# A change to a kernel

A Trainium2 kernel in Tile for eight cores. Each change is traced through the code before it is run; then its result is given, and at the end why.

## The inputs

From the reference program:

~~~python
D_MODEL = 2048
BATCH = 1
SEQ = 256
DEPTH = 1
HEAD_DIM = 128
ATTN_GROUPS = ((128, 1), (512, 4), (2048, 16))
N_GROUPS = 3
ATTN_HEADS_PER_GROUP = 8
ATTN_QKV_WIDTH = N_GROUPS * ATTN_HEADS_PER_GROUP * HEAD_DIM
ATTN_OUT_WIDTH = ATTN_HEADS_PER_GROUP * HEAD_DIM
HGRN_HEADS = 8
HGRN_KEY_DIM = 128
HGRN_VAL_DIM = 128
HGRN_WIDTH = HGRN_HEADS * HGRN_KEY_DIM
HGRN_CHUNK = 64
ROPE_THETA = 10000.0
NORM_EPS = 1e-6
D_FF = -(-8 * D_MODEL // (3 * 256)) * 256
IN_COLS = 3 * ATTN_QKV_WIDTH + 4 * HGRN_WIDTH + 2 * D_MODEL
kernel_name = "hybrid_dilated_attn_hgrn2_gated_block"
_drawn_inputs = setup_float32
def setup_float32(seed: int = 0) -> dict:
    key = jax.random.key(0)
    ks = jax.random.split(key, 16)
    f32 = jnp.float32
    def w(k, shape, fan_in):
        return jax.random.normal(k, shape, f32) * (fan_in ** -0.5)
    def gain(k, shape):
        return 1.0 + 0.02 * jax.random.normal(k, shape, f32)
    return {
        "x": jax.random.normal(ks[0], (BATCH, SEQ, D_MODEL), f32),
        "w_in": w(ks[1], (DEPTH, D_MODEL, IN_COLS), D_MODEL),
        "w_attn_branch": w(ks[2], (DEPTH, ATTN_OUT_WIDTH, D_MODEL), ATTN_OUT_WIDTH),
        "w_hgrn_branch": w(ks[3], (DEPTH, HGRN_HEADS * HGRN_VAL_DIM, D_MODEL), HGRN_HEADS * HGRN_VAL_DIM),
        "w_mix_out": w(ks[4], (DEPTH, D_MODEL, D_MODEL), D_MODEL),
        "hgrn_lower_bounds": 0.1 * jax.random.normal(ks[5], (DEPTH + 1, HGRN_WIDTH), f32),
        "hgrn_norm_gain": gain(ks[6], (DEPTH, HGRN_HEADS * HGRN_VAL_DIM)),
        "norm_mix_pre": gain(ks[7], (DEPTH, D_MODEL)),
        "norm_mix_post": gain(ks[8], (DEPTH, D_MODEL)),
        "w_ffn_gate_up": w(ks[9], (DEPTH, D_MODEL, 2 * D_FF), D_MODEL),
        "w_ffn_down": w(ks[10], (DEPTH, D_FF, D_MODEL), D_FF),
        "norm_ffn_pre": gain(ks[11], (DEPTH, D_MODEL)),
        "norm_ffn_post": gain(ks[12], (DEPTH, D_MODEL)),
    }
def setup_float32(seed=0):
    import zlib
    import numpy as np
    out = dict(_drawn_inputs(seed))
    spreads = {}
    factors = {'hgrn_lower_bounds': 5.505,
     'hgrn_norm_gain': 3.56,
     'norm_mix_post': 3.467,
     'norm_ffn_pre': 3.494,
     'norm_ffn_post': 5.042}
    for name, (base, spread) in spreads.items():
        noise = np.random.default_rng([zlib.crc32(name.encode()), seed]).standard_normal(out[name].shape)
        drawn = base * np.exp(spread * noise) if base else spread * noise
        out[name] = __import__('jax').numpy.asarray(drawn.astype(out[name].dtype))
    for name, factor in factors.items():
        out[name] = (out[name] * factor).astype(out[name].dtype)
    return out
def setup_inputs():
    return {k: jnp.asarray(v).astype(jnp.bfloat16) for k, v in setup_float32(0).items()}
~~~

## The kernel

This version passes the check below.

~~~python
import contextlib
import numpy as np
import ml_dtypes
import concourse.bass as bass
from concourse.kernels.custom_comms.operand import DstId, remote_transfer
from concourse.kernels.custom_comms.subchip_allgather import plan
from concourse.libnrt import PhysicalAddress
from concourse import mybir
BF = mybir.dt.bfloat16
F32 = mybir.dt.float32
AF = mybir.ActivationFunctionType
ALU = mybir.AluOpType
AX = mybir.AxisListType
GROUPS = [list(range(8))]
ALL = ("core_a", "core_b", "hbm")
EPS = 1e-6
NEG = -1e30
CHUNK_HALVES = (1, 2, 4, 8, 16, 32, 64, 128)
def input_shard_spec():
    return {
        "w_attn_branch": (None, None, ALL),
        "w_hgrn_branch": (None, None, ALL),
        "w_mix_out": (None, None, ALL),
        "w_ffn_down": (None, None, ALL),
        "hgrn_lower_bounds": (None, ALL),
        "hgrn_norm_gain": (None, ALL),
        "norm_mix_post": (None, ALL),
        "norm_ffn_pre": (None, ALL),
        "norm_ffn_post": (None, ALL),
    }
def constants():
    bf = ml_dtypes.bfloat16
    perm = np.zeros((128, 128), np.float32)
    for m in range(64):
        perm[m + 64, m] = -1.0
        perm[m, m + 64] = 1.0
    inv = 10000.0 ** (-np.arange(0, 128, 2, dtype=np.float32) / 128)
    ang = np.arange(256, dtype=np.float32)[None, :] * inv[:, None]
    cos = np.concatenate([np.cos(ang), np.cos(ang)], 0)
    sin = np.concatenate([np.sin(ang), np.sin(ang)], 0)
    rest = np.concatenate([perm, cos, sin], 1).astype(bf)
    return rest
def kernel(tc, ins, outs):
    nc = tc.nc
    V, S, G, T, SP = nc.vector, nc.scalar, nc.gpsimd, nc.tensor, nc.sync
    rest_np = constants()
    rest_d = nc.inline_tensor(rest_np, name="c_rest")
    half_np = np.zeros((2, 128), np.float32)
    half_np[0, :64] = 1.0
    half_np[1, 64:] = 1.0
    half_d = nc.inline_tensor(half_np, name="c_half")
    out = outs[0].flatten_outer_dims() if hasattr(outs[0], "flatten_outer_dims") else outs[0][0]
    w_in = ins["w_in"]
    ET = mybir.EngineType
    with contextlib.ExitStack() as es:
        es.enter_context(tc.manual_schedule(engines={ET.PE, ET.Activation, ET.DVE, ET.Pool, ET.SP}))
        P = es.enter_context(tc.sbuf_pool(name="keep", bufs=1))
        W = es.enter_context(tc.sbuf_pool(name="wts", bufs=1))
        PS = es.enter_context(tc.psum_pool(name="ps", bufs=1))
        def sb(shape, dt, name, **k):
            return P.tile(shape, dt, name=name, **k)
        AO = 102400
        XO = AO + 8192
        DO = XO + 8192
        def tp(shape, dt, name):
            n = mybir.dt.size(dt)
            for d in shape[1:]:
                n *= d
            if n > 1024:
                return P.tile(shape, dt, name=name, tag="t2k", bufs=3)
            return P.tile(shape, dt, name=name, tag="t1k" if n > 512 else "t512", bufs=5)
        nps = [0]
        def psum(shape=(128, 512), tag="mm", bufs=3):
            nps[0] += 1
            return PS.tile(list(shape), F32, name=f"ps{nps[0]}", tag=tag, bufs=bufs)
        ones_bf = sb([128, 128], BF, "ones_bf")
        V.memset(ones_bf[:], 1.0)
        ones_w = sb([128, 256], BF, "ones_w")
        V.memset(ones_w[:], 1.0)
        ones_f = sb([128, 256], F32, "ones_f")
        V.memset(ones_f[:], 1.0)
        eps = sb([128, 1], F32, "eps")
        V.memset(eps[:], EPS)
        mhalf = sb([128, 2], F32, "mhalf")
        V.memset(mhalf[:], -0.5)
        I32 = mybir.dt.int32
        ident = sb([128, 128], BF, "ident")
        G.memset(ident[:], 0.0)
        G.affine_select(out=ident[:], in_=ident[:], pattern=[[-1, 128]], compare_op=ALU.not_equal, fill=1.0, base=0, channel_multiplier=1)
        idx = W.tile([128, 3, 128], I32, name="idx", offset=86016)
        G.iota(idx[:, 0, :], pattern=[[1, 128]], base=0, channel_multiplier=0)
        G.iota(idx[:, 1, :], pattern=[[0, 128]], base=0, channel_multiplier=1)
        G.iota(idx[:, 2, :], pattern=[[-1, 128]], base=128, channel_multiplier=1)
        fidx = W.tile([128, 4, 128], F32, name="fidx", offset=87552)
        V.tensor_tensor(idx[:, 0, :], idx[:, 0, :], idx[:, 1, :], op=ALU.bitwise_xor)
        V.tensor_copy(fidx[:, 0, :], idx[:, 0, :])
        V.tensor_copy(fidx[:, 1, :], idx[:, 2, :])
        V.tensor_scalar(fidx[:, 2, :], fidx[:, 1, :], 128.0, None, op0=ALU.is_lt)
        V.tensor_tensor(fidx[:, 2, :], fidx[:, 2, :], fidx[:, 0, :], op=ALU.mult)
        lev = sb([128, 8, 128], BF, "lev")
        masks = sb([128, 6, 128], BF, "masks")
        G.memset(masks[:], 0.0)
        G.affine_select(out=masks[:, 0, :], in_=masks[:, 0, :], pattern=[[1, 128]], compare_op=ALU.is_ge, fill=NEG, base=0, channel_multiplier=-1)
        G.affine_select(out=masks[:, 1, :], in_=masks[:, 1, :], pattern=[[-1, 128]], compare_op=ALU.is_ge, fill=NEG, base=0, channel_multiplier=1)
        x_t = [W.tile([128, 2048], BF, name=f"x{h}", offset=XO + 4096 * h) for h in range(2)]
        xin = ins["x"]
        def xload(q, c, h):
            q.dma_start(out=x_t[h][:, c * 1024:(c + 1) * 1024], in_=xin[0, h * 128:(h + 1) * 128, c * 1024:(c + 1) * 1024])
        vec = sb([16, 128], BF, "vec")
        xload(SP, 0, 0)
        xload(SP, 0, 1)
        S.dma_start(out=vec[:], in_=ins["norm_mix_pre"][0, :].rearrange("(k p) -> k p", p=128))
        xload(S, 1, 0)
        xload(S, 1, 1)
        gpost = sb([1, 2, 256], BF, "gpost")
        vec2 = sb([5, 128], BF, "vec2")
        G.dma_start(out=vec2[0:2, :], in_=ins["hgrn_lower_bounds"][:, :])
        G.dma_start(out=vec2[2:3, :], in_=ins["hgrn_norm_gain"][:, :])
        G.dma_start(out=vec2[3:5, :], in_=ins["norm_ffn_pre"][0, :].rearrange("(k p) -> k p", p=128))
        G.dma_start(out=gpost[:, 0, :], in_=ins["norm_mix_post"][:, :])
        G.dma_start(out=gpost[:, 1, :], in_=ins["norm_ffn_post"][:, :])
        G.tensor_copy(lev[:, 7, :], ident[:])
        pid = SP.partition_id()
        rest = sb([128, rest_np.shape[1]], BF, "rest")
        o = 0
        perm = rest[:, o:o + 128]; o += 128
        cos = rest[:, o:o + 256]; o += 256
        sin = rest[:, o:o + 256]
        ws = {}
        woff = [0]
        pending = []
        depth = [3]
        def wdma(dst, src):
            ins_ = SP.dma_start(out=dst, in_=src)
            if len(pending) >= depth[0]:
                tc.add_manual_dep(ins_.ins, pending[-depth[0]].ins.name, mybir.DependencyInfo(mybir.DependencyClass.Sync, mybir.DependencyReason.DATA), reason="pace")
            pending.append(ins_)
        def wload(name, col, n):
            t = W.tile([128, 16, n], BF, name="w_" + name, offset=woff[0])
            woff[0] += 32 * n
            for k0, k1 in ((0, 5), (5, 10), (10, 16)):
                wdma(t[:, k0:k1, :], w_in[0, k0 * 128:k1 * 128, bass.ds(col, n)].rearrange("(k p) c -> p k c", p=128))
            ws[name] = t
        A = 9216
        odd = pid % 2
        hb = pid * 128
        pb = (pid // 2) * 256
        wload("fq", pb + (A + 1024) - odd * 1024, 256)
        wload("iv", pb + (A + 2048) - odd * (A + 2048 - 6144), 256)
        wload("g", hb + (A + 3072), 128)
        wload("qk0", pb + odd * 3072, 256)
        wload("qk1", pb + odd * 3072 + 1024, 256)
        wdma(rest[:], rest_d[:, :])
        half = sb([128, 1], F32, "half")
        SP.dma_start(out=half[:], in_=half_d[bass.ds(odd, 1), :].rearrange("o p -> p o"))
        wload("qk2", pb + odd * 3072 + 2048, 256)
        wload("vv", pb + odd * 1024 + 7168, 256)
        gb = pid * 256
        wload("gr", gb + (A + 6144), 256)
        wload("ga", gb + (A + 4096), 256)
        def sload(name, src, nk):
            t = W.tile([128, nk, 256], BF, name="w_" + name, offset=woff[0])
            woff[0] += nk * 512
            for k0 in range(0, nk, 4):
                wdma(t[:, k0:k0 + 4, :], src[k0 * 128:(k0 + 4) * 128, :].rearrange("(k p) c -> p k c", p=128))
            ws[name] = t
        sload("hb", ins["w_hgrn_branch"][0], 8)
        sload("ab", ins["w_attn_branch"][0], 8)
        sload("mix", ins["w_mix_out"][0], 16)
        xo = sb([128, 2, 256], BF, "xo")
        wgu = ins["w_ffn_gate_up"]
        fb = pid * 704
        guA = W.tile([128, 2, 16, 320], BF, name="guA", offset=0)
        guB = [W.tile([128, 16, 384], BF, name=f"guB{i}", offset=o_) for i, o_ in enumerate((20480, 86016))]
        gu_pieces = []
        for dst, c0 in ((guA[:, 0], 0), (guA[:, 1], 5632), (guB[0], 320), (guB[1], 5632 + 320)):
            for k0 in range(0, 16, 2):
                gu_pieces.append((dst, c0, k0))
        def gu_load(pieces):
            for dst, c0, k0 in pieces:
                wdma(dst[:, k0:k0 + 2, :], wgu[0, k0 * 128:(k0 + 2) * 128, bass.ds(fb + c0, dst.shape[-1])].rearrange("(k p) c -> p k c", p=128))
        depth[0] = 4
        gu_load(gu_pieces[:16])
        ra_all = sb([128, 2, 8, 256], BF, "ra_all")
        r_all = ra_all[:, 0].rearrange("p r (t c) -> p (r t c)", t=2).rearrange("p (t r c) -> p t r c", t=2, r=8)
        a_all = ra_all[:, 1].rearrange("p r (t c) -> p (r t c)", t=2).rearrange("p (t r c) -> p t r c", t=2, r=8)
        y_all = sb([128, 2, 2, 8, 128], BF, "y_all")
        cols = {n: sb([128, 8], F32, "cols_" + n) for n in ("z0", "z1", "h0", "h1")}
        q_all = sb([128, 2, 8, 2], F32, "q_all")
        fq = sb([128, 2, 256], BF, "fq")
        iv = sb([128, 2, 2, 128], BF, "iv")
        v12 = [sb([128, 2, 128], BF, f"v12_{t}") for t in range(2)]
        raws = [sb([128, 2, 256], BF, f"raw{g}") for g in range(2)]
        raw2 = [sb([128, 2, 128], BF, f"raw2_{t}") for t in range(2)]
        nsem = [0]
        block = [None]
        def rstd(dst, sums, inv):
            V.tensor_scalar(dst, sums, inv, EPS, op0=ALU.mult, op1=ALU.add)
            G.tensor_tensor(dst, dst, mhalf[:, 0:dst.shape[-1]], op=ALU.pow)
        def enter(landing, n):
            if block[0]:
                block[0].close()
            block[0] = contextlib.ExitStack()
            nsem[0] = 0
            return block[0].enter_context(tc.collective(replica_groups=GROUPS, sems=n, shared_outs=[t[:] for t in landing]))
        cc = enter([fq, iv, *v12, *raws, raw2[0]], 8)
        passed = cc.remote_sem_update_broadcast(cc.sems[7])
        passed_inc = passed.ins.remote_sem_inc()
        def swap(dst, src):
            s = cc.sems[nsem[0]]
            nsem[0] += 1
            for arm in tc.SwitchCoreId([mybir.EngineType.Pool], n=128):
                me = plan(2, 0)[arm.pa.phys]
                moves = []
                for hd, wr in enumerate(me.writes):
                    pa = PhysicalAddress.from_phys(wr.dst)
                    moves.append(remote_transfer(dst_ids=[DstId(rid=pa.rid, pnc=pa.pnc)], dma_engine_mask=wr.engines, remote_sem=s.sem, src=src[:, hd], dst=dst[:, me.rank]))
                cc.remote_dma_fused(moves)
            cc.wait_inc(s, 16, acquire=[dst])
        def gather(dst, src, pattern="R p f -> S p R f"):
            s = cc.sems[nsem[0]]
            nsem[0] += 1
            inc = cc.remote_dma_broadcast_einops(dst, src, remote_sem=s, repeat=pattern)
            cc.wait_inc(s, inc, acquire=[dst])
        def mm(shape=(128, 512)):
            return psum(shape)
        def sc_(shape=(128, 512)):
            return psum(shape, tag="sc")
        def keep_warm(n):
            warm = PS.tile([128, 1024], F32, name=f"warm{nps[0]}", tag="big", bufs=1)
            nps[0] += 1
            for i in range(n):
                T.matmul(warm[:, 0:256], lhsT=ones_bf[:], rhs=ones_w[:], start=True, stop=True)
        part = sb([128, 2, 3], F32, "part")
        V.memset(part[:, 0, 2:3], 0.0)
        sqj2 = W.tile([128, 2, 2048], BF, name="sqj", offset=DO)
        def v_square(h, i, c0, c1):
            V.tensor_tensor_reduce(out=sqj2[:, h, c0:c1], in0=x_t[h][:, c0:c1], in1=x_t[h][:, c0:c1], op0=ALU.mult, op1=ALU.add, scale=1.0, scalar=0.0, accum_out=part[:, h, i:i + 1])
        def a_square(h, i, c0, c1):
            S.activation(sqj2[:, h, c0:c1], x_t[h][:, c0:c1], AF.Square, accum_out=part[:, h, i:i + 1])
        v_square(0, 0, 0, 1024)
        keep_warm(14)
        warm_act = sb([128, 1], F32, "warm_act")
        S.activation(warm_act[:], ones_f[:, 0:1], AF.Exp)
        pv = PS.tile([128, 16], BF, name="pv", tag="mm", bufs=3)
        T.transpose(pv[:], vec[:], ident[0:16, 0:16])
        vt = sb([128, 24], F32, "vt")
        V.tensor_copy(vt[:, 0:16], pv[:])
        aT = W.tile([128, 16, 256], BF, name="aT", offset=AO)
        for kp in range(8):
            p = sc_() if kp % 2 else mm()
            for kk in range(2):
                for h in range(2):
                    k = kp * 2 + kk
                    T.matmul(p[:, kk * 256 + h * 128: kk * 256 + h * 128 + 128], lhsT=x_t[h][:, k * 128:(k + 1) * 128], rhs=ident[:], start=True, stop=True)
            for kk in range(2):
                k = kp * 2 + kk
                if kp % 2 == 0:
                    V.tensor_scalar(aT[:, k, :], p[:, kk * 256:kk * 256 + 256], vt[:, k:k + 1], None, op0=ALU.mult)
                else:
                    S.activation(aT[:, k, :], p[:, kk * 256:kk * 256 + 256], AF.Copy, scale=vt[:, k:k + 1])
        v_square(0, 1, 1024, 2048)
        v_square(1, 2, 512, 1024)
        a_square(1, 0, 0, 512)
        a_square(1, 1, 1024, 2048)
        ssq = sb([128, 2], F32, "ssq")
        V.tensor_reduce(ssq[:], part[:], axis=AX.X, op=ALU.add)
        r0 = sb([128, 2], F32, "r0")
        rstd(r0[:], ssq[:], 1.0 / 2048)
        dg0 = tp([128, 2, 128], F32, "dg0")
        for h in range(2):
            V.tensor_scalar(dg0[:, h, :], ident[:], r0[:, h:h + 1], None, op0=ALU.mult)
        r0b = sb([128, 256], F32, "r0b")
        def r0two():
            return r0b[:].unsqueeze(1).to_broadcast([128, 2, 256])
        def projT(p, off, w, c0=0, k0=0, k1=16):
            for k in range(k0, k1):
                T.matmul(p[:, off:off + 256], lhsT=w[:, k, c0:c0 + 128], rhs=aT[:, k, :], start=(k == 0), stop=(k == 15))
        def projPair(name):
            if name == "qk0":
                p = PS.tile([128, 1024], F32, name="p_qk0", tag="big", bufs=1)
                for k0, k1 in PIECES:
                    for hd in range(2):
                        projT(p, hd * 512, ws[name], hd * 128, k0, k1)
                return p[:].rearrange("p (a b) -> p a b", a=2)[:, :, 0:256]
            p = mm()
            for hd in range(2):
                projT(p, hd * 256, ws[name], hd * 128)
            return p[:].rearrange("p (a b) -> p a b", a=2)
        def sendPair(name, p, dst):
            snd = tp([128, 2, 256], BF, "snd_" + name)
            V.tensor_tensor(snd[:], p, r0two(), op=ALU.mult)
            swap(dst[:], snd[:])
        def projTok(p, name, h, k0, k1):
            for k in range(k0, k1):
                T.matmul(p[:, h * 512:h * 512 + 256], lhsT=aT[:, k, h * 128:(h + 1) * 128], rhs=ws[name][:, k, :], start=(k == 0), stop=(k == 15))
        def sendTok(name, p, dst):
            snd = tp([128, 2, 2, 128], BF, "snd_" + name)
            for h in range(2):
                S.activation(snd[:, :, h, :], p[:, h * 512:h * 512 + 256].rearrange("p (a b) -> p a b", a=2), AF.Copy, scale=r0[:, h:h + 1])
            swap(dst[:], snd[:])
        p_fq = [mm(), mm()]
        PIECES = ((0, 5), (5, 10), (10, 16))
        for k0, k1 in PIECES:
            for hd in range(2):
                projT(p_fq[hd], 0, ws["fq"], hd * 128, k0, k1)
            if k0 == 5:
                pv2 = PS.tile([128, 5], BF, name="pv2", tag="sc", bufs=3)
                T.transpose(pv2[:], vec2[:], ident[0:5, 0:5])
                pgf = sc_()
                T.matmul(pgf[:], lhsT=ones_bf[0:1, :], rhs=gpost[:].rearrange("p a b -> p (a b)"), start=True, stop=True)
        p_iv = PS.tile([128, 1024], F32, name="p_iv", tag="big", bufs=1)
        projTok(p_iv, "iv", 0, 0, 5)
        pb_ = sc_()
        for h in range(2):
            T.matmul(pb_[:, h * 128:(h + 1) * 128], lhsT=ones_f[:, 0:128], rhs=dg0[:, h, :], start=True, stop=True)
        S.activation(r0b[:], pb_[:, 0:256], AF.Copy)
        snd_fq = tp([128, 2, 256], BF, "snd_fq")
        for hd in range(2):
            V.tensor_tensor(snd_fq[:, hd], p_fq[hd][:, 0:256], r0b[:], op=ALU.mult)
        swap(fq[:], snd_fq[:])
        projTok(p_iv, "iv", 1, 0, 5)
        for h in range(2):
            projTok(p_iv, "iv", h, 5, 10)
        gp = sb([128, 2, 256], F32, "gp")
        gmp, gfp = gp[:, 0], gp[:, 1]
        for n, step in ((2, 4), (4, 16)):
            V.tensor_scalar(idx[:, 1, :], idx[:, 0, :], step - 1, None, op0=ALU.bitwise_and)
            V.tensor_scalar(masks[:, n, :], idx[:, 1, :], 0.0, NEG, op0=ALU.not_equal, op1=ALU.mult)
            G.affine_select(out=masks[:, n + 1, :], in_=masks[:, n, :], pattern=[[-1, 128]], compare_op=ALU.is_ge, fill=NEG, base=0, channel_multiplier=1)
        V.tensor_copy(vt[:, 16:21], pv2[:])
        lbt = sb([128, 4], F32, "lbt")
        V.tensor_tensor(lbt[:, 0:1], vt[:, 17:18], vt[:, 16:17], op=ALU.subtract)
        S.activation(lbt[:, 0:1], lbt[:, 0:1], AF.Exp)
        V.tensor_scalar(lbt[:, 0:1], lbt[:, 0:1], 1.0, None, op0=ALU.add)
        V.reciprocal(lbt[:, 1:2], lbt[:, 0:1])
        V.tensor_scalar(lbt[:, 2:3], lbt[:, 1:2], -1.0, 1.0, op0=ALU.mult, op1=ALU.add)
        V.tensor_scalar(lbt[:, 1:2], lbt[:, 1:2], 1e-18, None, op0=ALU.max)
        lb, oml = lbt[:, 1:2], lbt[:, 2:3]
        for h in range(2):
            projTok(p_iv, "iv", h, 10, 16)
        ex = tp([128, 256], F32, "ex")
        S.activation(ex[:], fq[:, 0, :], AF.Exp, scale=-1.0)
        th = tp([128, 256], F32, "th")
        S.activation(th[:], fq[:, 1, :], AF.Tanh, scale=0.5)
        sendTok("iv", p_iv, iv)
        S.activation(gp[:], pgf[:].rearrange("p (a b) -> p a b", a=2), AF.Copy)
        V.tensor_scalar(ex[:], ex[:], 1.0, None, op0=ALU.add)
        sg = tp([128, 256], F32, "sg")
        V.reciprocal(sg[:], ex[:])
        ff = tp([128, 256], F32, "ff")
        V.tensor_scalar(ff[:], sg[:], oml, lb, op0=ALU.mult, op1=ALU.add)
        lg = tp([128, 256], F32, "lg")
        S.activation(lg[:], ff[:], AF.Ln)
        kh = sb([128, 256], BF, "kh")
        V.tensor_scalar(kh[:], ff[:], -1.0, 1.0, op0=ALU.mult, op1=ALU.add)
        V.tensor_scalar(th[:], th[:], 0.5, 0.5, op0=ALU.mult, op1=ALU.add)
        qs = sb([128, 256], BF, "qs")
        V.tensor_tensor(qs[:], fq[:, 1, :], th[:], op=ALU.mult)
        pg = mm()
        projT(pg, 0, ws["g"])
        b = tp([128, 256], F32, "b")
        V.tensor_tensor_scan(b[:], ones_f[:], lg[:], 0.0, op0=ALU.mult, op1=ALU.add)
        D = W.tile([128, 8, 256], F32, name="D", offset=DO)
        for l, h in enumerate(CHUNK_HALVES):
            bv = b[:].rearrange("p (j two h) -> p j two h", two=2, h=h)
            dv = D[:, l, :].rearrange("p (j two h) -> p j two h", two=2, h=h)
            ref = bv[:, :, 0, h - 1:h].to_broadcast([128, 128 // h, h])
            (G if l % 2 else V).tensor_tensor(dv[:, :, 0, :], ref, bv[:, :, 0, :], op=ALU.subtract)
            V.tensor_tensor(dv[:, :, 1, :], bv[:, :, 1, :], ref, op=ALU.subtract)
        gx = tp([128, 256], F32, "gx")
        V.tensor_tensor(gx[:], pg[:, 0:256], r0b[:], op=ALU.mult)
        p_qk0 = projPair("qk0")
        apid = S.partition_id()
        for h in range(2):
            S.activation(xo[:, h, :], x_t[h][:, bass.ds(apid * 256, 256)], AF.Copy)
        E = W.tile([128, 8, 256], BF, name="E", offset=XO)
        S.activation(E[:], D[:], AF.Exp)
        gex = tp([128, 256], F32, "gex")
        S.activation(gex[:], gx[:], AF.Tanh, scale=0.5)
        sendPair("qk0", p_qk0, raws[0])
        for l in range(7):
            V.tensor_scalar(lev[:, l, :], fidx[:, 2, :], float(2 ** l), None, op0=ALU.is_ge)
        V.tensor_tensor(lev[:, 0:6, :], lev[:, 0:6, :], lev[:, 1:7, :], op=ALU.subtract)
        Qe = W.tile([128, 8, 256], BF, name="Qe", offset=XO + 4096)
        Ke = sb([128, 8, 256], BF, "Ke")
        V.tensor_tensor(Qe[:], E[:], qs[:].unsqueeze(1).to_broadcast([128, 8, 256]), op=ALU.mult)
        V.tensor_tensor(Ke[:], E[:], kh[:].unsqueeze(1).to_broadcast([128, 8, 256]), op=ALU.mult)
        V.tensor_scalar(gex[:], gex[:], 1.0, 0.25, op0=ALU.add, op1=ALU.mult)
        gs = sb([128, 256], F32, "gs")
        V.scalar_tensor_tensor(gs[:], gx[:], vt[:, 18:19], gex[:], op0=ALU.mult, op1=ALU.mult)
        vi = iv[:, 0]
        p_qk1 = projPair("qk1")
        sendPair("qk1", p_qk1, raws[1])
        def send2(t):
            p = mm()
            for hd in range(2):
                for k in range(16):
                    T.matmul(p[:, hd * 128:hd * 128 + 128], lhsT=ws["qk2"][:, k, hd * 128:hd * 128 + 128], rhs=aT[:, k, t * 128:t * 128 + 128], start=(k == 0), stop=(k == 15))
            snd = tp([128, 2, 128], BF, f"snd_qk2{t}")
            V.tensor_tensor(snd[:], p[:, 0:256].rearrange("p (a b) -> p a b", a=2), r0b[:, t * 128:t * 128 + 128].unsqueeze(1).to_broadcast([128, 2, 128]), op=ALU.mult)
            swap(raw2[t][:], snd[:])
        def sendv(t):
            p = mm()
            for k in range(16):
                T.matmul(p[:, 0:256], lhsT=aT[:, k, t * 128:(t + 1) * 128], rhs=ws["vv"][:, k, :], start=(k == 0), stop=(k == 15))
            snd = tp([128, 2, 128], BF, f"snd_vv{t}")
            S.activation(snd[:], p[:, 0:256].rearrange("p (a b) -> p a b", a=2), AF.Copy, scale=r0[:, t:t + 1])
            swap(v12[t][:], snd[:])
        qk = [[sb([128, 2, 128], BF, f"qk{g}_{t}") for t in range(2)] for g in range(3)]
        def rotary(g, t):
            sl = slice(t * 128, t * 128 + 128)
            raw = raw2[t][:] if g == 2 else raws[g][:, :, sl]
            prot = sc_()
            for i in range(2):
                T.matmul(prot[:, i * 128:i * 128 + 128], lhsT=perm, rhs=raw[:, i], start=True, stop=True)
            t1 = tp([128, 2, 128], BF, f"t1_{g}{t}")
            V.tensor_tensor(t1[:], raw, cos[:, sl].unsqueeze(1).to_broadcast([128, 2, 128]), op=ALU.mult)
            t2 = tp([128, 2, 128], BF, f"t2_{g}{t}")
            V.tensor_tensor(t2[:], prot[:, 0:256].rearrange("p (a b) -> p a b", a=2), sin[:, sl].unsqueeze(1).to_broadcast([128, 2, 128]), op=ALU.mult)
            V.tensor_tensor(qk[g][t][:], t1[:], t2[:], op=ALU.add)
        at = [W.tile([128, 8, 128], BF, name=f"at{blk}", offset=XO + 2048 * blk) for blk in range(2)]
        def levels(blk, hf):
            sl = slice(blk * 128, (blk + 1) * 128)
            p = sc_()
            for q in range(4):
                l = hf * 4 + q
                if l < 7:
                    T.matmul(p[:, q * 128:(q + 1) * 128], lhsT=Ke[:, l, sl], rhs=Qe[:, l, sl], start=True, stop=True)
                else:
                    T.matmul(p[:, q * 128:(q + 1) * 128], lhsT=kh[:, sl], rhs=qs[:, sl], start=True, stop=True)
            V.tensor_tensor(at[blk][:, hf * 4:hf * 4 + 4, :], p[:].rearrange("p (a b) -> p a b", a=4), lev[:, hf * 4:hf * 4 + 4, :], op=ALU.mult)
        def sum_levels(blk):
            a = at[blk]
            for n in (4, 2, 1):
                V.tensor_tensor(a[:, 0:n], a[:, 0:n], a[:, n:2 * n], op=ALU.add)
        ao = sb([128, 128], BF, "ao")
        ors = [sb([128, 2], F32, f"ors{blk}") for blk in range(2)]
        def hgrn_out(blk):
            po = sc_()
            n = 1 if blk else 8
            for l in range(n):
                T.matmul(po[:, 0:128], lhsT=at[blk][:, l, :], rhs=vi[:, blk, :], start=(l == 0), stop=(l == n - 1 and not blk))
            if blk:
                T.matmul(po[:, 0:128], lhsT=ao[:], rhs=vi[:, 0, :], start=False, stop=True)
            osq = tp([128, 128], BF, f"osq{blk}")
            S.activation(osq[:], po[:, 0:128], AF.Square, accum_out=ors[blk][:, 0:1])
            return po
        def hgrn_norm(blk, po):
            on = tp([128, 128], BF, f"on{blk}")
            S.activation(on[:], po[:, 0:128], AF.Copy, scale=ors[blk][:, 1:2])
            return on
        def hgrn_send(blk, on):
            pm = PS.tile([128, 128], BF, name=f"pm{blk}", tag="sc", bufs=3)
            T.transpose(pm[:], on[:], ident[:])
            rT = sb([128, 128], BF, f"rT{blk}")
            V.tensor_tensor(rT[:], pm[:], gs[:, blk * 128:blk * 128 + 128], op=ALU.mult)
            gather(r_all[:, blk], rT[:])
        vv = [[iv[:, 1, t] for t in range(2)]] + [[v12[t][:, g] for t in range(2)] for g in range(2)]
        scale = 128 ** -0.5
        def scores(qb, fill=None):
            nk = qb + 1
            sc = PS.tile([128, 1024], F32, name="sc1", tag="big", bufs=1) if qb else sc_()
            for c in range(3 * nk):
                g, kb = c // nk, c % nk
                if c == 2 * nk and fill:
                    fill()
                T.matmul(sc[:, c * 128:c * 128 + 128], lhsT=qk[g][qb][:, 0, :], rhs=qk[g][kb][:, 1, :], start=True, stop=False)
                T.matmul(sc[:, c * 128:c * 128 + 128], lhsT=ident[:], rhs=masks[:, 2 * g + (kb if qb else 1), :], start=False, stop=True)
            return sc
        def row_max(qb, sc):
            nm = sb([128, 4], F32, f"nm{qb}")
            V.tensor_reduce(nm[:, 0:1], sc[:, 0:384 * (qb + 1)], axis=AX.X, op=ALU.max)
            V.tensor_scalar(nm[:, 1:2], nm[:, 0:1], -scale, None, op0=ALU.mult)
            return nm
        def exps(qb, sc, nm):
            n = 384 * (qb + 1)
            pr = tp([128, n], BF, f"pr{qb}")
            S.activation(pr[:], sc[:, 0:n], AF.Exp, bias=nm[:, 1:2], scale=scale, accum_out=nm[:, 2:3])
            return pr
        def inv_sum(qb, nm):
            V.reciprocal(nm[:, 3:4], nm[:, 2:3])
            dg = tp([128, 128], BF, f"dg{qb}")
            V.tensor_scalar(dg[:], ident[:], nm[:, 3:4], 0.5, op0=ALU.mult, op1=ALU.mult)
            return dg
        def probsT(qb, pr, dg):
            nk = qb + 1
            pT = tp([128, 3 * nk, 128], BF, f"pT{qb}")
            for lo in range(0, 3 * nk, 3):
                pp = sc_()
                for c in range(lo, lo + 3):
                    T.matmul(pp[:, (c - lo) * 128:(c - lo + 1) * 128], lhsT=pr[:, c * 128:(c + 1) * 128], rhs=dg[:], start=True, stop=True)
                dst, src = pT[:, lo:lo + 3, :], pp[:, 0:384].rearrange("p (a b) -> p a b", b=128)
                S.activation(dst, src, AF.Copy)
            return pT
        def attend(qb, pT):
            nk = qb + 1
            pat = sc_()
            for c in range(3 * nk):
                g, kb = c // nk, c % nk
                T.matmul(pat[:, 0:128], lhsT=vv[g][kb], rhs=pT[:, c, :], start=(c == 0), stop=(c == 3 * nk - 1))
            attT = sb([128, 128], BF, f"attT{qb}")
            V.tensor_copy(attT[:], pat[:, 0:128])
            gather(a_all[:, qb], attT[:])
        sgate = [sb([128, 2, 2, 128], F32, f"sgate{t}") for t in range(2)]
        def gate_mm(p, nm_, t, m, k0=0, k1=16):
            for k in range(k0, k1):
                T.matmul(p[:, m * 128:m * 128 + 128], lhsT=ws[nm_][:, k, m * 128:m * 128 + 128], rhs=aT[:, k, t * 128:t * 128 + 128], start=(k == 0), stop=(k == 15))
        def gate_out(p, nm_, t):
            s_ = sgate[t][:, :, 0 if nm_ == "ga" else 1]
            V.tensor_tensor(s_, p[:, 0:256].rearrange("p (m c) -> p m c", m=2), r0b[:, t * 128:t * 128 + 128].unsqueeze(1).to_broadcast([128, 2, 128]), op=ALU.mult)
            S.activation(s_, s_, AF.Tanh, scale=0.5)
        def branches(t):
            def part(p, m, i):
                nm_, src = (("ab", a_all), ("hb", r_all))[i]
                for h in range(8):
                    T.matmul(p[:, i * 128:(i + 1) * 128], lhsT=ws[nm_][:, h, m * 128:(m + 1) * 128], rhs=src[:, t, h, :], start=(h == 0), stop=(h == 7))
            pp = [mm(), mm()]
            if t:
                part(pp[0], 0, 1)
                part(pp[1], 1, 1)
            for m in range(2):
                p = pp[m]
                part(p, m, 0)
                if not t:
                    part(p, m, 1)
                o_ = tp([128, 2, 128], F32, f"gated{t}{m}")
                V.scalar_tensor_tensor(o_[:], sgate[t][:, m], 1.0, p[:, 0:256].rearrange("p (m c) -> p m c", m=2), op0=ALU.add, op1=ALU.mult)
                y = sb([128, 128], BF, f"y{t}{m}")
                V.tensor_tensor(y[:], o_[:, 0], o_[:, 1], op=ALU.add)
                gather(y_all[:, t, m], y[:])
        def gather_ssq(src, name):
            sq = tp([128, 256], BF, name + "_sq")
            acc = sb([128, 1], F32, name + "_acc")
            S.activation(sq[:], src, AF.Square, accum_out=acc[:])
            gather(cols[name][:], acc[:], "R p f -> S p (R f)")
        def total_rstd(parts, name):
            r = sb([128, 1], F32, name + "_r")
            V.tensor_reduce(r[:], parts[:], axis=AX.X, op=ALU.add)
            rstd(r[:], r[:], 1.0 / 2048)
            return r
        KO = [*range(0, 16, 2), *range(1, 16, 2)]
        def mix(t):
            pz = mm()
            for k in KO:
                T.matmul(pz[:, 0:256], lhsT=y_all[:, t, k % 2, k // 2, :], rhs=ws["mix"][:, k, :], start=(k == 0), stop=(k == 15))
            return pz
        hb = [sb([128, 256], BF, f"hb{t}") for t in range(2)]
        hg = [sb([128, 2, 128], BF, f"hg{t}") for t in range(2)]
        def residual(t, pz, r1):
            zn = tp([128, 256], F32, f"zn{t}")
            V.scalar_tensor_tensor(zn[:], pz[:, 0:256], r1[:], gmp, op0=ALU.mult, op1=ALU.mult)
            V.tensor_tensor(hb[t][:], zn[:], xo[:, t, :], op=ALU.add)
            pht = PS.tile([128, 2, 128], BF, name=f"pht{t}", tag="sc", bufs=3)
            for m in range(2):
                T.transpose(pht[:, m, :], hb[t][:, m * 128:(m + 1) * 128], ident[:])
            last = None
            for m in range(2):
                last = V.tensor_scalar(hg[t][:, m, :], pht[:, m, :], vt[:, 19 + m:20 + m], None, op0=ALU.mult)
                gather(h_all[:, t, m], hg[t][:, m, :])
            return last
        send2(0)
        rotary(0, 0)
        cc.wait_inc(cc.sems[7], passed_inc, acquire=[raw2[0][:]])
        levels(0, 0)
        sendv(0)
        levels(0, 1)
        rotary(1, 0)
        sendv(1)
        rotary(2, 0)
        p_gr = mm()
        gate_mm(p_gr, "gr", 0, 0, 0, 8)
        sc0 = scores(0)
        nm0 = row_max(0, sc0)
        pr0 = exps(0, sc0, nm0)
        po0 = hgrn_out(0)
        dgA = inv_sum(0, nm0)
        rstd(ors[0][:, 1:2], ors[0][:, 0:1], 1.0 / 128)
        gate_mm(p_gr, "gr", 0, 0, 8, 16)
        gate_mm(p_gr, "gr", 0, 1)
        pT0 = probsT(0, pr0, dgA)
        on0 = hgrn_norm(0, po0)
        gate_out(p_gr, "gr", 0)
        p_ga = mm()
        gate_mm(p_ga, "ga", 0, 0, 0, 8)
        h_all = W.tile([128, 2, 2, 8, 128], BF, name="h_all", offset=DO)
        cc = enter([ra_all, y_all, *cols.values(), h_all, raw2[1]], 17)
        attend(0, pT0)
        hgrn_send(0, on0)
        rotary(0, 1)
        gate_mm(p_ga, "ga", 0, 0, 8, 16)
        levels(1, 0)
        rotary(1, 1)
        send2(1)
        levels(1, 1)
        sum_levels(1)
        p = sc_()
        T.matmul(p[:, 0:128], lhsT=Ke[:, 7, 0:128], rhs=Qe[:, 7, 128:256], start=True, stop=True)
        S.activation(ao[:], p[:, 0:128], AF.Copy)
        gate_mm(p_ga, "ga", 0, 1)
        gate_out(p_ga, "ga", 0)
        branches(0)
        rotary(2, 1)
        p_gr = mm()
        gate_mm(p_gr, "gr", 1, 0, 0, 8)
        po1 = []
        def fill1():
            po1.append(hgrn_out(1))
            gate_mm(p_gr, "gr", 1, 0, 8, 16)
        sc1 = scores(1, fill1)
        nm1 = row_max(1, sc1)
        pr1 = exps(1, sc1, nm1)
        rstd(ors[1][:, 1:2], ors[1][:, 0:1], 1.0 / 128)
        dgB = inv_sum(1, nm1)
        pz0 = mix(0)
        gather_ssq(pz0[:, 0:256], "z0")
        on1 = hgrn_norm(1, po1[0])
        gate_mm(p_gr, "gr", 1, 1)
        pT1 = probsT(1, pr1, dgB)
        r10 = total_rstd(cols["z0"], "r10")
        hgrn_send(1, on1)
        p_ga = mm()
        gate_mm(p_ga, "ga", 1, 0, 0, 8)
        attend(1, pT1)
        gate_mm(p_ga, "ga", 1, 0, 8, 16)
        gate_mm(p_ga, "ga", 1, 1, 0, 12)
        hold = residual(0, pz0, r10)
        depth[0] = 5
        pending.extend([hold] * 5)
        gu_load(gu_pieces[16:])
        gather_ssq(hb[0][:], "h0")
        gate_out(p_gr, "gr", 1)
        gate_mm(p_ga, "ga", 1, 1, 12, 16)
        gate_out(p_ga, "ga", 1)
        branches(1)
        def r2_rows(t, r):
            dr = tp([128, 128], F32, f"dr{t}")
            V.tensor_scalar(dr[:], ident[:], r[:], None, op0=ALU.mult)
            p1 = sc_()
            T.matmul(p1[:, 0:128], lhsT=ones_f[:, 0:128], rhs=dr[:], start=True, stop=True)
            r2 = sb([128, 2, 128], F32, f"r2row{t}")
            S.activation(r2[:, 0, :], p1[:, 0:128], AF.Copy)
            S.activation(r2[:, 1, :], p1[:, 0:128], AF.Copy, scale=0.5)
            return r2
        def hs(t, k):
            return h_all[:, t, k % 2, k // 2, :]
        def gu_part(p, t, jp, wi, tiles=None):
            wg, wu, c0, nt = ((guA[:, 0], guA[:, 1], 0, 2), (guB[0], guB[1], 0, 2), (guB[0], guB[1], 256, 1))[jp]
            for jj in tiles or range(nt):
                o_ = (wi * nt + jj) * 128
                for k in range(16) if jp else KO:
                    T.matmul(p[:, o_:o_ + 128], lhsT=(wu if wi else wg)[:, k, c0 + jj * 128:c0 + (jj + 1) * 128], rhs=hs(t, k), start=(k == 0), stop=(k == 15))
        def gu_mm(t, jp):
            p = mm()
            gu_part(p, t, jp, 0)
            gu_part(p, t, jp, 1)
            return p
        def mixed_mm(t):
            p = sc_()
            for k in KO:
                T.matmul(p[:, 0:128], lhsT=hs(t, k), rhs=guA[:, :, k, 256:320], start=(k == 0), stop=(k == 15))
            return p
        def mixed_out(t, p, r):
            rh = sb([128, 1], F32, f"rh{t}")
            V.tensor_scalar(rh[:], r[:], 0.5, None, op0=ALU.mult)
            e = tp([128, 64], F32, f"ex{t}")
            S.activation(e[:], p[:, 0:64], AF.Tanh, scale=rh[:])
            u = tp([128, 64], F32, f"ux{t}")
            V.tensor_scalar(u[:], p[:, 64:128], r[:], rh[:], op0=ALU.mult, op1=ALU.mult)
            V.tensor_tensor(u[:], u[:], p[:, 0:64], op=ALU.mult)
            a = tp([128, 2, 64], BF, f"ax{t}")
            V.scalar_tensor_tensor(a[:], e[:].unsqueeze(1).to_broadcast([128, 2, 64]), 1.0, u[:].unsqueeze(1).to_broadcast([128, 2, 64]), op0=ALU.add, op1=ALU.mult)
            return a
        def mixed_send(t, a):
            p = PS.tile([128, 128], BF, name=f"pax{t}", tag="sc", bufs=3)
            T.transpose(p[:], a[:].rearrange("p a b -> p (a b)"), ident[:])
            a5 = sb([128, 128], BF, f"act{t}_5")
            S.activation(a5[:], p[:], AF.Copy, scale=half[:])
            gather(act[t][:, 5], a5[:])
        pair = [sb([128, 4, 128], BF, f"pair{t}") for t in range(2)]
        def mixed_merge(t):
            v = act[t][:, 5].rearrange("p (a two) f -> p a two f", two=2)
            V.tensor_tensor(pair[t][:], v[:, :, 0], v[:, :, 1], op=ALU.add)
        def gu_out(t, jp, p, r2):
            nt = 1 if jp == 2 else 2
            n = nt * 128
            tmp = sb([128, 2, 2, 128], F32, "tmp", bufs=2)
            V.tensor_tensor(tmp[:, :, 0:nt], p[:, 0:2 * n].rearrange("p (w a b) -> p w a b", w=2, a=nt), r2.unsqueeze(2).to_broadcast([128, 2, nt, 128]), op=ALU.mult)
            e = tp([128, 2, 128], F32, "e")
            S.activation(e[:, 0:nt], tmp[:, 0, 0:nt], AF.Tanh, scale=0.5)
            V.tensor_tensor(tmp[:, 1, 0:nt], tmp[:, 0, 0:nt], tmp[:, 1, 0:nt], op=ALU.mult)
            a = sb([128, nt, 128], BF, f"act{t}_{jp}")
            V.scalar_tensor_tensor(a[:], e[:, 0:nt], 1.0, tmp[:, 1, 0:nt], op0=ALU.add, op1=ALU.mult)
            return t, jp, a
        def gu_send(t, jp, a):
            for jj in range(a.shape[1]):
                gather(act[t][:, jp * 2 + jj], a[:, jj, :])
        wd_src = ins["w_ffn_down"][0].rearrange("(r f) c -> f r c", r=8)
        wd = []
        depth[0] = 3
        for j, row in enumerate((0, 128, 320, 448, 576, 256)):
            t = W.tile([128, 8, 256], BF, name=f"w_d{j}", offset=32768 + j * 4096)
            if j < 5:
                for r in (0, 4):
                    wdma(t[:, r:r + 4], wd_src[row:row + 128, r:r + 4])
            else:
                even_odd = wd_src[row:row + 64].rearrange("f (a two) c -> two f a c", two=2)
                for i in range(2):
                    wdma(t[i * 64:i * 64 + 64, 0:4], even_odd[i])
            wd.append(t)
        g00 = mm()
        gu_part(g00, 0, 0, 0)
        r20 = total_rstd(cols["h0"], "r20")
        gu_part(g00, 0, 0, 1)
        r2a = r2_rows(0, r20)
        a00 = gu_out(0, 0, g00, r2a)
        pz1 = mix(1)
        gather_ssq(pz1[:, 0:256], "z1")
        x0 = mixed_mm(0)
        g01 = PS.tile([128, 1024], F32, name="g01", tag="big", bufs=1)
        gu_part(g01, 0, 1, 0)
        r11 = total_rstd(cols["z1"], "r11")
        g02 = mm()
        gu_part(g02, 0, 2, 0)
        residual(1, pz1, r11)
        gather_ssq(hb[1][:], "h1")
        ax0 = mixed_out(0, x0, r20)
        h_tok = W.tile([128, 8, 256], BF, name="h_tok", offset=57344)
        act = [W.tile([128, 6, 8, 128], BF, name="act0", offset=AO), W.tile([128, 6, 8, 128], BF, name="act1", offset=65536)]
        z_all = ra_all[:].rearrange("p t r c -> p (t r c)").rearrange("p (t c r f) -> p t c r f", t=2, c=2, r=8)
        cc = enter([h_tok, *act, ra_all, q_all], 20)
        gu_send(*a00)
        gu_part(g01, 0, 1, 1)
        gu_part(g02, 0, 2, 1)
        gu_send(*gu_out(0, 1, g01, r2a))
        r21 = total_rstd(cols["h1"], "r21")
        gu_send(*gu_out(0, 2, g02, r2a))
        g10 = gu_mm(1, 0)
        mixed_send(0, ax0)
        r2b = r2_rows(1, r21)
        gu_send(*gu_out(1, 0, g10, r2b))
        x1 = mixed_mm(1)
        ax1 = mixed_out(1, x1, r21)
        mixed_merge(0)
        g11 = gu_mm(1, 1)
        mixed_send(1, ax1)
        gu_send(*gu_out(1, 1, g11, r2b))
        g12 = gu_mm(1, 2)
        gu_send(*gu_out(1, 2, g12, r2b))
        mixed_merge(1)
        gather(h_tok[:], hb[1][:])
        def down_mm(th, p, c0, c1):
            tiles = [(act[th][:, j, r, :], wd[j][:, r, c0:c1]) for j in range(5) for r in range(8)]
            tiles += [(pair[th][:, r, :], wd[5][:, r, c0:c1]) for r in range(4)]
            for n, (lhsT, rhs) in enumerate(tiles):
                T.matmul(p, lhsT=lhsT, rhs=rhs, start=(n == 0), stop=(n == len(tiles) - 1))
        zq = [sb([128, 2], F32, f"zq{th}") for th in range(2)]
        def down_square(th, p, c):
            zj = tp([128, 128], BF, f"zj{th}{c}")
            S.activation(zj[:], p, AF.Square, accum_out=zq[th][:, c:c + 1])
        def down_send(th, p, c):
            zg = sb([128, 128], BF, f"zg{th}{c}")
            last = V.tensor_tensor(zg[:], p, gfp[:, c * 128:c * 128 + 128], op=ALU.mult)
            gather(z_all[:, th, c], zg[:])
            return last
        def final_rstd(th):
            r3 = sb([128, 2], F32, f"r3_{th}")
            V.tensor_reduce(r3[:, 0:1], q_all[:, th].rearrange("p r c -> p (r c)"), axis=AX.X, op=ALU.add)
            S.activation(r3[:, 0:1], r3[:, 0:1], AF.Sqrt, scale=1.0 / 2048, bias=eps[:])
            V.reciprocal(r3[:, 1:2], r3[:, 0:1])
            return r3[:, 1:2]
        def out_rows(th):
            return outs[0][0, th * 128:(th + 1) * 128, :].rearrange("p (r c) -> p r c", r=8)
        sq_warm = sb([128, 1], F32, "sq_warm")
        S.activation(sq_warm[:], ones_f[:, 0:1], AF.Sqrt)
        pd0 = mm()
        down_mm(0, pd0[:, 0:256], 0, 256)
        for c in range(2):
            down_square(0, pd0[:, c * 128:c * 128 + 128], c)
        gather(q_all[:, 0], zq[0][:], "R p f -> S p R f")
        zg0 = sb([128, 256], F32, "zg0")
        V.tensor_tensor(zg0[:], pd0[:, 0:256], gfp, op=ALU.mult)
        r30 = final_rstd(0)
        o0 = sb([128, 256], BF, "o0")
        V.scalar_tensor_tensor(o0[:], zg0[:], r30, hb[0][:], op0=ALU.mult, op1=ALU.add)
        o_all = z_all[:, 0].rearrange("p c r f -> p (c r f)").rearrange("p (r f) -> p r f", r=8)
        gather(o_all, o0[:])
        ps_ = [mm(), mm()]
        for c in range(2):
            down_mm(1, ps_[c][:, 0:128], c * 128, c * 128 + 128)
            down_square(1, ps_[c][:, 0:128], c)
            if c:
                gather(q_all[:, 1], zq[1][:], "R p f -> S p R f")
            last = down_send(1, ps_[c][:, 0:128], c)
        out0 = SP.dma_start(out=out_rows(0), in_=o_all)
        tc.add_manual_dep(out0.ins, last.ins.name, mybir.DependencyInfo(mybir.DependencyClass.Sync, mybir.DependencyReason.DATA), reason="pace")
        r31 = final_rstd(1)
        fo = W.tile([128, 8, 2, 128], BF, name="fo", offset=77824)
        dst = out_rows(1)
        z = z_all[:, 1].rearrange("p c r f -> p r c f")
        ho = h_tok[:].rearrange("p r (c f) -> p r c f", c=2)
        def store(q, a, b):
            q.dma_start(out=dst[:, a:b], in_=fo[:, a:b].rearrange("p r c f -> p r (c f)"))
        ph = [sc_()[:].rearrange("p (a b) -> p a b", a=4) for c in range(2)]
        for c in range(2):
            T.matmul(ph[c], lhsT=ident[:], rhs=ho[:, 4:8, c], start=True, stop=False)
        dg3 = sb([128, 128], BF, "dg3")
        V.tensor_scalar(dg3[:], ident[:], r31, None, op0=ALU.mult)
        for c in range(2):
            T.matmul(ph[c], lhsT=dg3[:], rhs=z[:, 4:8, c], start=False, stop=True)
            S.activation(fo[:, 4:8, c], ph[c], AF.Copy)
        def finish(r_a, r_b, c0, c1):
            V.tensor_scalar(fo[:, r_a:r_b, c0:c1], z[:, r_a:r_b, c0:c1], r31, None, op0=ALU.mult)
            V.tensor_tensor(fo[:, r_a:r_b, c0:c1], fo[:, r_a:r_b, c0:c1], ho[:, r_a:r_b, c0:c1], op=ALU.add)
        finish(0, 2, 0, 1)
        finish(0, 2, 1, 2)
        store(SP, 0, 2)
        finish(2, 4, 0, 2)
        store(SP, 2, 4)
        store(S, 4, 8)
        block[0].close()
~~~

## The check

Each version is built for the chip and then run in the instruction-level simulator with its race detector on. The run must end, and the outputs must be finite and agree with the reference within bounds. A version can fail by a data race, a semaphore race, a deadlock, NaN or inf, wrong values, a read of memory that it has not written, or a refusal by the build. The simulator fills memory that was never written with NaN and refuses most reads of bytes that still belong to an earlier tile. Tile gives a tile its slot at its first write; tiles of one tag take their slots in the order in which the code first writes them, while other ready work may be reordered; a deadlock over slots is found when the kernel is built.

## Change 1, to the kernel above

~~~diff
--- before.py
+++ after.py
@@ -810,8 +810,7 @@
             T.matmul(ph[c], lhsT=dg3[:], rhs=z[:, 4:8, c], start=False, stop=True)
             S.activation(fo[:, 4:8, c], ph[c], AF.Copy)
         def finish(r_a, r_b, c0, c1):
-            V.tensor_scalar(fo[:, r_a:r_b, c0:c1], z[:, r_a:r_b, c0:c1], r31, None, op0=ALU.mult)
-            V.tensor_tensor(fo[:, r_a:r_b, c0:c1], fo[:, r_a:r_b, c0:c1], ho[:, r_a:r_b, c0:c1], op=ALU.add)
+            V.scalar_tensor_tensor(fo[:, r_a:r_b, c0:c1], z[:, r_a:r_b, c0:c1], r31, ho[:, r_a:r_b, c0:c1], op0=ALU.mult, op1=ALU.add)
         finish(0, 2, 0, 1)
         finish(0, 2, 1, 2)
         store(SP, 0, 2)
~~~

### Trace

1. The diff has one hunk, in `finish`. Two VectorE instructions, a `tensor_scalar` that writes `fo = z * r31` and a `tensor_tensor` that adds `ho` into `fo` in place, become one `scalar_tensor_tensor` that writes `fo = z * r31 + ho`. Buffers touched: `fo` (offset 77824), `z` (a view of `ra_all`), `ho` (a view of `h_tok`, offset 57344) and `r31` (a [128, 1] F32 slice). No tag, semaphore, PSUM bank or tile is added or removed.

2. Shapes. The calls are `finish(0, 2, 0, 1)`, `finish(0, 2, 1, 2)` and `finish(2, 4, 0, 2)`.
 - First: `fo[:, 0:2, 0:1]` is [128, 2, 1, 128]; `z[:, 0:2, 0:1]` comes from `z_all[:, 1].rearrange("p c r f -> p r c f")`, giving [128, 2, 1, 128]; `ho[:, 0:2, 0:1]` from `"p r (c f) -> p r c f"`, c=2, gives [128, 2, 1, 128].
 - Last: all three are [128, 2, 2, 128].
 
 The three operands agree in every trip.

3. Does the pattern fit the instruction's dimension count? In the last trip `fo` and `ho` are contiguous over r, c and f: r steps 256, c steps 128, f steps 1, so each collapses to 512 elements. `z` has r step 128, c step 1024, f step 1: three free dimensions [128,2],[1024,2],[1,128] that do not merge, because c is outside r in memory. The removed `tensor_tensor` had `fo` and `ho` only, while `z` went through a `tensor_scalar`. So the question is whether a two-tensor instruction with a scalar admits a partition dimension plus three free dimensions on one input.

4. The kernel's own uses supply evidence. In `gu_out`, `V.tensor_tensor(tmp[:, :, 0:nt], p..., r2.unsqueeze(2).to_broadcast([128, 2, nt, 128]))` carries three free dimensions with a zero step for nt=2, so `tensor_tensor` takes three. For `scalar_tensor_tensor`, `mixed_out` uses `e[:].unsqueeze(1).to_broadcast([128, 2, 64])`, two free dimensions, and `branches` and `gu_out` use two. The Trainium skill's page on DVE scalar operands names `s3s3d3_tt` as three 3-D patterns with no immediates, which leaves three free dimensions if the partition is counted apart. That layout is not stated to be the one for `scalar_tensor_tensor`; the skill does not give that instruction's limit. A two-free-dimension limit would refuse only the third call; the first two have c of length 1 and reduce to two.

5. Operand legality. `r31` is `r3[:, 1:2]`, an F32 SBUF pointer scalar; `residual` passes `r1[:]`, also F32 [128, 1], with an SBUF addend and a PSUM stream. In `o0`, `V.scalar_tensor_tensor(o0[:], zg0[:], r30, hb[0][:], op0=ALU.mult, op1=ALU.add)` uses the same operation pair, the same scalar form, SBUF inputs and a BF output. All operands start at partition 0, so the differing-quadrant hold and hang of VectorE does not arise.

6. Can values shift? The old form rounds z * r31 to bf16 in `fo`, then adds `ho` and rounds again. The new form keeps the product in fp32 and rounds once, since VectorE computes in FP32 internally. The operand order is (in0 op0 scalar) op1 in1, as `o0` uses it: z * r31 + ho. The result is the same quantity, closer to exact.

7. Are `z` and `ho` ready? `z` rows come from `gather(z_all[:, th, c], zg[:])` in `down_send(1, ...)`, each with `cc.wait_inc(s, inc, acquire=[dst])`; both c=0 and c=1 are issued before `finish`. `ho` comes from `gather(h_tok[:], hb[1][:])`, acquired likewise. Previously VectorE read `z` and `ho` too, in separate instructions on the same engine; the merged one needs both acquisitions, which Tile tracks by access. PE reads `ho[:, 4:8]` and `z[:, 4:8]`, reads only.

8. Does a removed instruction carry an order that another relied on? `fo`'s region 77824..81919 overlaps `act1` (65536 + 12288 = 77824, ending exactly there), so `act1` does not reach it. `w_d` tiles run 32768 to 57344, and `h_tok` 57344 to 61440. Bytes 77824 to 81920 lay under earlier weights; the first writer of `fo` is `S.activation(fo[:, 4:8, c], ...)`, and a tile claims its slot at first write, unchanged. VectorE's write is to rows 0:4, disjoint.

9. The stores: `store(SP, 0, 2)` reads `fo[:, 0:2]` written by the first two calls; `store(SP, 2, 4)` reads the third call's bytes. Each byte has exactly one writer now instead of two, and the read-after-write on `fo` between the pair is gone with the intermediate.

10. Weighing: no ordering, space or value fault follows. The riskiest access is the third call's `z[:, 2:4, 0:2]` with three unmerged free dimensions; the `gu_out` broadcast line and the three-dimensional layout support it, though not for this instruction by name. The forecast is a pass, with a build refusal as the remaining possibility.

Verdict before the run: it passes the check (chance of passing: 88 in 100).

### Result

The version was refused by the build.

~~~text
AssertionError: scalar_tensor_tensor: in0 lowers to [[4096, 128], [128, 2], [1024, 2], [1, 128]], which has 3 free dimensions of more than one element; the compiler back end takes at most two besides the partition dimension (contiguous dimensions merge: slice or rearrange the operand so that they do, or issue one scalar_tensor_tensor per outer index) (the compiler back end: "ScalarTensorTensor instruction requires 2D or 3D inputs")
~~~

## Trying a fix

Steps 3 and 10 named this access: the third call's `z[:, 2:4, 0:2]`. The message's in0 is that slice, [128, 2], [1024, 2], [1, 128] after the partition pair [4096, 128], three free dimensions where two are allowed. A repair has to issue one `scalar_tensor_tensor` per c there.

~~~diff
--- before.py
+++ after.py
@@ -815,5 +815,6 @@
         finish(0, 2, 1, 2)
         store(SP, 0, 2)
-        finish(2, 4, 0, 2)
+        finish(2, 4, 0, 1)
+        finish(2, 4, 1, 2)
         store(SP, 2, 4)
         store(S, 4, 8)
~~~

With c of length 1 every operand keeps only r and f as free dimensions, the form of the first two calls, which the build did not name. Together the two calls write all of `fo[:, 2:4]` before `store(SP, 2, 4)` reads it. No tile, semaphore or PSUM bank is added, and the single rounding to bf16 stays. The remaining risk is small: a second refusal hidden behind the first one. Chance of passing: 96 in 100.

The patched version passed the check.

The run confirms that calls with c of length 1 pass the build and the check; it was not made on a chip. The patch cures the fault, adds no ordering and keeps each addition fused, at the price of a fourth `scalar_tensor_tensor`. "A repair has to issue one `scalar_tensor_tensor` per c there" is too strict: one per r would leave two free dimensions in `z`. The code shows no other place to mend.

## Why change 1 failed

The deciding rule comes from the message: `scalar_tensor_tensor` takes at most two free dimensions of more than one element besides the partition, counted after contiguous ones merge. In `z` the c step lies outside the r step, so with both c in one slice nothing merges.

In the passing kernel the same slice of `z` went through `V.tensor_scalar`, which the build accepted with three free dimensions; the `tensor_tensor` then read only `fo` and `ho`, contiguous there.

On a chip. The build refuses this version, so no program exists and nothing reaches a chip.

The trace in hindsight. Step 3 derived the pattern that decided the case, and step 4 said that a two-dimension limit "would refuse only the third call". The failure was in sight. Step 4 went wrong in its evidence: the `gu_out` broadcast is a `tensor_tensor`, a different instruction, and `s3s3d3_tt` was read as three free dimensions "if the partition is counted apart", for a layout that the trace itself could not tie to `scalar_tensor_tensor`. Step 10 then counted both as support for a pass.

The printed code leaned the other way: the `scalar_tensor_tensor` call in `mixed_out` needs two free dimensions, and those in `branches`, `gu_out`, `residual` and `o0` need one. Step 4 counts two for `branches` and `gu_out`, but there the two are contiguous and merge. No printed call showed three accepted. That alone does not prove the limit, but it left the third call without precedent, which 88 did not reflect.

Step 5 is wrong that `residual` has an SBUF addend: its call uses `op1=ALU.mult`, so `gmp` is a factor; of the two calls cited, only `o0` shows the multiply-add pair. Step 8 says that the region of `fo` "overlaps" `act1`, which its own figures deny: `act1` ends at 77824, where `fo` begins. Neither slip bears on the refusal. Steps 6, 7 and 9, on rounding, readiness and the stores, agree with the code, and the patched version passed with the same fused arithmetic.

To carry over. For any `scalar_tensor_tensor`, including one that fuses a `tensor_scalar` and a `tensor_tensor`, drop each operand's dimensions of one element, merge the contiguous ones and check that at most two free dimensions remain. Acceptance of three by either separate instruction does not carry over to the fused one.
